# A change to a kernel

A Trainium2 kernel in Tile. Each change is traced through the code before it is run; then its result is given, and at the end why.

## The inputs

From the reference program:

~~~python
D_MODEL = 1024
BATCH = 1
SEQ = 512
DEPTH = 2
DEC_BATCH = 8
DEC_SEQ = 16
PAST_LEN = 256
CHUNK = 64
N_PREV_CHUNKS = 8
WINDOW = N_PREV_CHUNKS * CHUNK
BAND = (N_PREV_CHUNKS + 1) * CHUNK
N_HEADS = 8
HEAD_DIM = 64
ATTN_W = N_HEADS * HEAD_DIM
CONV_W = 512
CONV_K = 3
REL_CLIP = 128
N_REL = 2 * REL_CLIP + 1
D_FF = 2816
EPS = 1e-6
NEG_INF = -1e30
IN_COLS = 3 * CONV_W + 3 * ATTN_W + 2 * D_MODEL
kernel_name = "hybrid_shortconv_chunkband_macaron_step"
_drawn_inputs = setup_inputs
def setup_inputs(seed: int = 0) -> dict:
    key = jax.random.key(seed)
    ks = jax.random.split(key, 24)
    f32 = jnp.float32
    kv_rows = min(WINDOW, PAST_LEN)
    def nrm(k, shape, scale):
        return jax.random.normal(k, shape, f32) * scale
    def gain(k, shape):
        return 1.0 + 0.02 * jax.random.normal(k, shape, f32)
    return {
        "x_prompt": nrm(ks[0], (BATCH, SEQ, D_MODEL), 1.0),
        "x_sample": nrm(ks[1], (DEC_BATCH, DEC_SEQ, D_MODEL), 1.0),
        "cache_k": nrm(ks[2], (DEPTH, DEC_BATCH, kv_rows, N_HEADS, HEAD_DIM), 1.0),
        "cache_v": nrm(ks[3], (DEPTH, DEC_BATCH, kv_rows, N_HEADS, HEAD_DIM), 1.0),
        "state_conv": nrm(ks[4], (DEPTH, DEC_BATCH, CONV_K - 1, CONV_W), 1.0),
        "norm_ffn1": gain(ks[5], (DEPTH, D_MODEL)),
        "w_ffn1_gu": nrm(ks[6], (DEPTH, D_MODEL, 2 * D_FF), D_MODEL ** -0.5),
        "w_ffn1_down": nrm(ks[7], (DEPTH, D_FF, D_MODEL), D_FF ** -0.5),
        "norm_mix": gain(ks[8], (DEPTH, D_MODEL)),
        "w_in": nrm(ks[9], (DEPTH, D_MODEL, IN_COLS), D_MODEL ** -0.5),
        "b_gate": nrm(ks[10], (DEPTH, 2 * D_MODEL), 0.02),
        "w_conv": nrm(ks[11], (DEPTH, CONV_K, CONV_W), CONV_K ** -0.5),
        "rel_bias": nrm(ks[12], (DEPTH, N_HEADS, N_REL), 0.1),
        "w_conv_out": nrm(ks[13], (DEPTH, CONV_W, D_MODEL), CONV_W ** -0.5),
        "w_attn_out": nrm(ks[14], (DEPTH, ATTN_W, D_MODEL), ATTN_W ** -0.5),
        "w_o": nrm(ks[15], (DEPTH, D_MODEL, D_MODEL), D_MODEL ** -0.5),
        "norm_ffn2": gain(ks[16], (DEPTH, D_MODEL)),
        "w_ffn2_gu": nrm(ks[17], (DEPTH, D_MODEL, 2 * D_FF), D_MODEL ** -0.5),
        "w_ffn2_down": nrm(ks[18], (DEPTH, D_FF, D_MODEL), D_FF ** -0.5),
        "norm_final": gain(ks[19], (D_MODEL,)),
    }
def setup_inputs(seed=0):
    import zlib
    import numpy as np
    out = dict(_drawn_inputs(seed))
    spreads = {}
    factors = {'norm_ffn1': 3.304,
     'b_gate': 29.241,
     'rel_bias': 20.466,
     'norm_ffn2': 5.412,
     'norm_final': 8.049}
    for name, (base, spread) in spreads.items():
        noise = np.random.default_rng([zlib.crc32(name.encode()), seed]).standard_normal(out[name].shape)
        drawn = base * np.exp(spread * noise) if base else spread * noise
        out[name] = __import__('jax').numpy.asarray(drawn.astype(out[name].dtype))
    for name, factor in factors.items():
        out[name] = (out[name] * factor).astype(out[name].dtype)
    return out
~~~

## The kernel

This version passes the check below. Parts that the changes do not touch are left out, as marked.

~~~python
from contextlib import ExitStack
import numpy as np
import concourse.bass as bass
import concourse.tile as tile
from concourse import mybir
from concourse._compat import with_exitstack
from concourse.masks import make_identity
F32 = mybir.dt.float32
F32R = mybir.dt.float32r
AF = mybir.ActivationFunctionType
ALU = mybir.AluOpType
PSUM = bass.MemoryType.PSUM
P = 128
D = 1024
L = 2
SEQ = 512
NB = 8
TS = 16
T = SEQ + NB * TS
HT = T // 2
PAST = 256
H = 8
HD = 64
AW = H * HD
CW = 512
FF = 2816
KT = D // P
FT = FF // P
FH = FT // 2
CT = CW // P
CHUNK = 64
CLIP = 128
CH = 1024
EPS = 1e-6
NEG = -1e30
USEG = 2 + TS
NP = KT // 2
NT = T // P
FFNS = {"a0": ((4, 2, 4, 4, 4, 4), 4), "b0": ((2, 4, 4, 4, 8), 0),
        "a1": ((2, 4, 4, 4, 4, 4), 0), "b1": ((2, 4, 4, 4, 5, 3), 0)}
PARTS = slice(0, 3 * P), slice(3 * P, T)
XT4, XN6, XT7, X21, X22, X11, XT5 = range(7)
UW = 2 + SEQ + NB * USEG
O_G1, O_GM, O_G2, O_GF = 0, L * KT, 2 * L * KT, 3 * L * KT
O_BG = O_GF + KT
# ... lines 46 to 51 stand in the diff
    for n in chunks:
        ms = list(range(KT)) if held else []
# ... lines 54 to 60 stand in the diff
        j0 += n
    return out + [("cut", None)] + [("down", [(m, held)]) for m in range(KT)]
def mixer_order():
    mix = lambda *rows: ("mix", rows)
    out = [("v", None)] + [mix(("q", p), ("k", p)) for p in range(AW // P)]
    for c in range(0, CT, 2):
        out += [mix(("C", c + i), ("V", c + i)) for i in range(2)] + [mix(("B", c), ("B", c + 1))]
    gates = [mix(("g", m), ("g", m + 1)) for m in range(0, 2 * KT, 2)]
    out += gates[:2] + [("co", m) for m in range(4)]
    for i, g in enumerate(gates[2:]):
        name, m = ("co", 4 + 2 * i) if i < 2 else ("ao", 2 * i - 4)
        out += [g, (name, m), (name, m + 1)]
    return out + [("o", m) for m in range(KT)]
def kinds():
    out = []
    def plain(n):
        out.extend([8] * (n // 8) + [n % 8] * (n % 8 > 0))
    def ffn(name):
        held = 0
        for what, a in ffn_order(name):
            if what == "gu":
                plain(held)
                held = 0
                out.append("gu")
            elif what == "std":
                held += 2 * KT
# ... lines 87 to 92 stand in the diff
    for l in range(L):
        ffn(f"a{l}")
        held = 0
        for what, _ in mixer_order():
            if what == "mix":
                plain(held)
                held = 0
                out.append("mix")
            else:
                held += {"v": KT * AW // P, "o": KT}.get(what, CT)
        plain(held)
        ffn(f"b{l}")
    return out
def two(ps):
    return ps[:, :, :HT]
def halves(t):
    return t.rearrange("p (a b) -> p a b", a=2)
@with_exitstack
def trunk(ctx: ExitStack, tc: tile.TileContext, xin, wst, small, pbias, samplebias, kcache, vcache,
          yout, ko, vo, co):
    nc = tc.nc
    PE, DVE, ACT, POOL, SP = nc.tensor, nc.vector, nc.scalar, nc.gpsimd, nc.sync
    cp = ctx.enter_context(tc.tile_pool(name="cp", bufs=1))
    xp = ctx.enter_context(tc.tile_pool(name="xp", bufs=1))
    hp = ctx.enter_context(tc.tile_pool(name="hp", bufs=KT))
    wp = ctx.enter_context(tc.tile_pool(name="wp", bufs=3))
    tp = ctx.enter_context(tc.tile_pool(name="tp", bufs=4))
    sp = ctx.enter_context(tc.tile_pool(name="sp", bufs=2))
    ps = ExitStack()
    banks = {}
    def layout(name, pairs):
        ps.close()
        banks.clear()
        for tag, n in (("acc", 2 * pairs), ("pr", 4 - 4 * pairs), ("att", 4)):
            if n:
                banks[tag] = ps.enter_context(
                    tc.tile_pool(name=f"{tag}{name}", bufs=n, space=PSUM, reuse_waits="tile"))
    ORDERED = {mybir.EngineType.PE, mybir.EngineType.DVE, mybir.EngineType.Activation}
    def acc(name):
        return banks["acc"].tile([P, 2, 512], F32, tag="acc", name=name)
    def att(name):
        return banks["att"].tile([P, 512], F32, tag="att", name=name)
# ... lines 135 to 138 left out
    def split(hi, lo, src):
        ACT.copy(hi, src)
        DVE.tensor_tensor(out=lo, in0=src, in1=hi.bitcast(F32), op=ALU.subtract)
    slabs, n = [], 0
    for kind in kinds():
        if kind in ("gu", "mix"):
            slabs += [(kind, n, i) for i in range(4)]
            n += 2
        else:
            slabs.append(("plain", n, kind * P))
# ... lines 149 to 152 left out
    def load(i):
        while len(raws) <= i:
            n = len(raws)
            raw = wp.tile([P, CH], F32, tag="raw", name=f"raw{n}", bufs=3)
# ... lines 157 to 160 left out
        DVE.tensor_tensor(out=out, in0=a, in1=b, op=ALU.add)
    h1, h2 = slice(0, CH // 2), slice(CH // 2, CH)
    whole = slice(0, CH)
    sources = {}
    def source(i):
        if i >= len(slabs):
            return None
        if i not in sources:
            kind, n, arg = slabs[i]
            ra = load(n)
            if kind == "plain":
                sources[i] = [(ra, slice(0, arg))]
            elif arg == 0:
                sources[i] = [(ra, whole)]
            else:
                rb = load(n + 1)
                if arg == 1 and kind == "gu":
                    st = sums[n] = pool[0].tile([P, CH], F32, tag="s65", name=f"s65_{n}", bufs=1)
# ... lines 179 to 181 left out
                elif arg == 1:
                    flush()
                    st = sums[n] = spool[0].tile([P, CH // 2], F32, tag="s6", name=f"s6_{n}", bufs=1)
# ... lines 185 to 188 left out
                elif arg == 2:
                    if kind == "gu":
# ... lines 191 to 197 left out
    def prep(i):
        if i < len(ready) or i >= len(slabs):
            return
        assert i == len(ready)
        parts = source(i)
        hi = wp.tile([P, CH], F32R, tag="whi", name=f"whi{i}", bufs=3)
        lo = wp.tile([P, CH], F32R, tag="wlo", name=f"wlo{i}", bufs=3)
        ready.append((hi, lo))
        o = 0
        for src, c in parts:
            d = slice(o, o + c.stop - c.start)
            o = d.stop
            ACT.copy(hi[:, d], src[:, c])
            pending.append((lo[:, d], src[:, c], hi[:, d]))
    def flush():
        for lo, src, hi in pending:
            DVE.tensor_tensor(out=lo, in0=src, in1=hi.bitcast(F32), op=ALU.subtract)
        pending.clear()
    used = [0]
    def slab(hold=False):
        flush()
        i = used[0]
        used[0] += 1
        while len(ready) < min(i + 2, len(slabs)):
            prep(len(ready))
            flush()
        prep(i + 2)
        if not hold:
            flush()
        return ready[i], slabs[i]
    def ahead():
        source(len(ready))
    def begin():
        prep(used[0] + 2)
    def quiet():
        used[0] += 1
        return ready[used[0] - 1]
# ... lines 235 to 237 left out
    class Tiles:
        def __init__(self):
            self.cur = None
            self.at = self.n = 0
        def take(self):
            if self.at == self.n:
                self.cur, (kind, _, width) = slab(hold[0])
                assert kind == "plain"
                self.at, self.n = 0, width // P
            j = self.at
            self.at += 1
            return tuple(c[:, j * P : (j + 1) * P] for c in self.cur)
    tiles = Tiles()
    def soon():
        return tc.high_priority(offset=300)
    def steps(ps, ops, at=()):
        n = len(ops)
        for k, (xh, xl) in enumerate(ops):
# ... lines 256 to 263 left out
    def product(ps, ops, at=()):
        for _ in steps(ps, ops, at):
            pass
    def block(ps, s, half, ops, ks, start, stop):
        for kp in ks:
            w = [z[:, (half * NP + kp) * P : (half * NP + kp + 1) * P] for z in s]
            xh, xl = ops(kp)
# ... lines 271 to 283 left out
    POOL.tensor_scalar(out=less, in0=sm[:, O_GM : O_GM + L * KT], scalar1=-1.0, scalar2=None, op0=ALU.mult)
# ... lines 285 to 288 left out
            raws.append(wp.tile([P, CH], F32, tag="raw", name="raw0", bufs=3))
# ... lines 290 to 292 left out
    def norm(name, goff, ssum):
        out = []
        for k in range(KT):
            g = sm[:, goff + k : goff + k + 1]
            hi = hp.tile([P, T], F32R, tag="hhi", name=f"hhi{name}_{k}")
            lo = hp.tile([P, T], F32R, tag="hlo", name=f"hlo{name}_{k}")
# ... lines 299 to 323 left out
    class Stats:
        def __init__(self, name):
            self.name = name
            self.s = sp.tile([P, NT], F32, tag="nrms", name=f"nrms{name}", bufs=3)
            self.r = sp.tile([P, NT], F32, tag="ninv", name=f"ninv{name}", bufs=2)
# ... lines 329 to 343 left out
        DVE.tensor_tensor(out=halves(out), in0=two(ps), in1=halves(rr), op=ALU.mult)
    class Expand(Stats):
        def __init__(self, fp, name, goff, prev):
            super().__init__(name)
            self.fp, self.goff, self.prev = fp, goff, prev
            self.ssum = fp.tile([P, T], F32, tag="ssum", name=f"ssum{name}", bufs=1)
            self.rho = fp.tile([P, T], F32, tag="rho", name=f"rho{name}", bufs=1)
            self.ops, self.late = [], []
            self.sq = self.rest = self.rr = None
            self.known = False
        def final(self, m, square=True):
            kp, odd = divmod(m, 2)
            n = f"{self.name}_{kp}"
            if not odd:
                self.E = self.fp.tile([P, 3, HT], F32, name=f"xe{n}", tag="even", bufs=1)
                hi = self.fp.tile([P, 7, HT], F32R, name=f"xhi{n}", tag=f"xhi{kp}")
                lo = self.fp.tile([P, 7, HT], F32R, name=f"xlo{n}", tag=f"xlo{kp}")
                self.ops.append((hi, lo))
            else:
                O = self.fp.tile([P, 5, HT], F32, name=f"xo{n}", tag="odd", bufs=1)
            E = self.E
            hi, lo = self.ops[kp]
# ... lines 366 to 369 left out
            B = O[:, 3:5] if odd else E[:, 0:3:2]
# ... lines 371 to 380 left out
            else:
# ... lines 382 to 389 left out
                def rest():
                    ACT.copy(hi[:, 0:3], O[:, 0:3])
                    self.late.append((lo[:, 0:3], O[:, 0:3], hi[:, 0:3]))
                    if end:
                        self.flush()
# ... lines 395 to 401 left out
        def flush(self):
            for lo, src, hi in self.late:
                DVE.tensor_tensor(out=lo, in0=src, in1=hi.bitcast(F32), op=ALU.subtract)
            self.late.clear()
# ... lines 406 to 443 left out
    def opening(fp, name, goff, n, put, tails):
        ACT.copy(early, epst)
        ex = Expand(fp, name, goff, None)
        h = []
        whi, wlo = (wp.tile([P, CH], F32R, tag=f"w{t}", name=f"w{t}0", bufs=3) for t in ("hi", "lo"))
        ready.append((whi, wlo))
        for k in range(KT):
            g = sm[:, goff + k : goff + k + 1]
            hi = hp.tile([P, T], F32R, tag="hhi", name=f"hhi{name}_{k}")
            lo = hp.tile([P, T], F32R, tag="hlo", name=f"hlo{name}_{k}")
            ACT.activation(hi, x[k], AF.Copy, scale=g)
            c = slice(k * P, (k + 2) * P)
            if k % 2 == 0:
                ACT.copy(whi[:, c], raws[0][:, c])
            DVE.scalar_tensor_tensor(out=lo, in0=x[k], scalar=g, in1=hi.bitcast(F32),
                                     op0=ALU.mult, op1=ALU.subtract)
            if k % 2 == 0:
                DVE.tensor_tensor(out=wlo[:, c], in0=raws[0][:, c], in1=whi[:, c].bitcast(F32),
                                  op=ALU.subtract)
            h.append((hi, lo))
        flush()
        made = {2: (0, 1), 3: (2, 3), 4: (4,), 5: (5, 6), 6: (7,)}
        us, gs, ps = [], [], []
        def out(i):
            j, up = divmod(i, 2)
            if not up:
# ... lines 470 to 473 left out
                else:
                    ACT.copy(halves(gs[j]), two(ps[i]))
                return
            u = tmp(f"u{name}_{j}") if j > 1 else sp.tile([P, T], F32, tag="rr", name=f"u{name}_{j}", bufs=2)
            us.append(u)
            if j:
                scaled(u, ps[i], ex.rho)
                DVE.tensor_tensor(out=u, in0=u, in1=gs[j], op=ALU.mult)
            else:
                ACT.copy(halves(u), two(ps[i]))
        def begun():
            ex.total(att(f"nps{name}"))
            ex.root()
            ex.diagonal()
        at = {2: {4: begun}, 3: {1: lambda: ex.spread([att(f"nbc{name}_{a}")[:, :HT] for a in range(2)])}}
        for i in range(2 * n):
            ps.append(acc(f"po{name}_{i}"))
            product(ps[i], h, at.get(i, {}))
            if i > 1:
                out(i - 1)
            if i == 0:
                for k in range(KT):
# ... lines 496 to 499 left out
                    if k == 4:
                        flush()
            if i == 1:
                continue
            if i == 3:
                g, u = gs[0], us[0]
                DVE.tensor_tensor(out=g, in0=g, in1=ex.rho, op=ALU.mult)
                ACT.activation(g, g, AF.Silu)
                DVE.tensor_tensor(out=u, in0=u, in1=ex.rho, op=ALU.mult)
            flush()
            for m in made.get(i, ()):
                ex.final(m, False)
            if i == 3:
                DVE.tensor_tensor(out=u, in0=u, in1=g, op=ALU.mult)
            if i == max(made):
                ex.rest()
        ahead()
        begin()
        out(2 * n - 1)
        def parts(j, u):
            hi = hp.tile([P, T], F32R, tag="hhi", name=f"ahi{name}_{j}")
            lo = hp.tile([P, T], F32R, tag="hlo", name=f"alo{name}_{j}")
            split(hi, lo, u)
            put(j, (hi, lo))
        for j in sorted(range(n), key=lambda j: j < 2):
            tails.append(lambda j=j: parts(j, us[j]))
        ex.rest = None
        return ex
    def seven(n, bank, X, c1, u2, c5, first, second, third, last):
        def new(i):
            return bank(f"m{i}{n}")[:, :HT]
        def mul(ps, s, half, x, start):
            for ks in (range(NP // 2), range(NP // 2, NP)):
                block(ps, s, half, x, ks, start, True)
                yield
# ... lines 535 to 538 left out
        yield from mul(pa, s, 0, X["11"], True)
        with soon():
            ACT.copy(c1, pa)
        pb = new("b")
        yield from mul(pb, s, 1, X["21"], True)
        with soon():
            first(pb)
        s = weights()
        yield from mul(pa, s, 0, X["N6"], False)
        with soon():
            ACT.copy(u2, pa)
        pc = new("c")
        yield from mul(pc, s, 1, X["T5"], True)
        with soon():
            ACT.copy(c5, pc)
        s = weights()
        yield from mul(pa, s, 0, X["T7"], False)
        with soon():
            second(pa)
        yield from mul(pc, s, 1, X["22"], False)
        with soon():
            third(pc)
        s = weights()
# ... lines 562 to 577 stand in the diff
            s0, s1 = quiet(), quiet()
            mul(pa, s0, 0, X11, every, True, True)
            ACT.copy(c1, pa)
            if ex.rest:
                ex.rest()
            flush()
            if new:
                add(ex.ssum, ex.ssum, ex.sq6)
                ex.add()
            for t in tails[:2]:
                t()
            mul(pc, s1, 1, XT5, every, True, True)
            ACT.copy(c5, pc)
            if new:
                mul(pb, s0, 1, X21, most, True, True)
                mul(pa, s1, 0, XN6, most, False, True)
                mul(pb, s0, 1, X21, end, True, True)
                mul(pa, s1, 0, XN6, end, False, True)
            else:
                mul(pa, s1, 0, XN6, every, False, True)
                mul(pb, s0, 1, X21, every, True, True)
            ACT.copy(u2, pa)
            add(u[:, t1], pb, c1)
            for t in tails[2:]:
                t()
            tails.clear()
            s2 = quiet()
            prep(len(ready))
            flush()
            def third():
                mul(pc, s2, 1, X22, every, False, True)
                add(u[:, t2], pc, u2)
            if new:
                third()
                ex.total(acc(f"nps{n}")[:, 0])
                ex.root()
                ex.diagonal()
                prep(len(ready))
            mul(pa, s2, 0, XT7, every, False, True)
            add(g[:, t2], pa, c5)
            flush()
            if new:
                nbc = acc(f"nbc{n}")
                ex.spread([nbc[:, a, :HT] for a in range(2)])
            DVE.tensor_tensor(out=g[:, t2], in0=g[:, t2], in1=rho[:, t2], op=ALU.mult)
            if not new:
                third()
                prep(len(ready))
                flush()
            s3 = slab(True)[0]
        else:
            s0 = quiet()
            mul(pa, s0, 0, X11, every, True, True)
            ACT.copy(c1, pa)
            prep(used[0] + 1)
# ... lines 633 to 638 stand in the diff
            s1 = slab(True)[0]
            flush()
            mul(pa, s1, 0, XN6, every, False, True)
            ACT.copy(u2, pa)
            mul(pc, s1, 1, XT5, every, True, True)
            ACT.copy(c5, pc)
            s2 = slab(True)[0]
            mul(pa, s2, 0, XT7, every, False, True)
            add(g[:, t2], pa, c5)
            DVE.tensor_tensor(out=g[:, t2], in0=g[:, t2], in1=rho[:, t2], op=ALU.mult)
            flush()
            ahead()
            mul(pc, s2, 1, X22, every, False, True)
            add(u[:, t2], pc, u2)
            s3 = slab(True)[0]
            ahead()
        mul(pa, s3, 0, XT4, every, False, True)
        DVE.tensor_tensor(out=g[:, t1], in0=pa, in1=rho[:, t1], op=ALU.mult)
        ACT.activation(g, g, AF.Silu, scale=-1.0)
        flush()
# ... lines 659 to 676 stand in the diff
        hold[0] = True
        if plain:
            ex = opening(fp, name, goff, plain, act.__setitem__, tails)
        for what, a in ffn_order(name):
            if what in ("std", "cut"):
# ... lines 682 to 688 stand in the diff
                for t in tails:
                    t()
                tails.clear()
            if after is not None and js[0] == last:
                nxt = nxt or after()
            if end and js[0] == last:
                nxt.all([act[j] for j in js])
                break
            for m, js in a:
                pd = acc(f"pd{name}_{js[0]}_{m}")
                product(pd, [act[j] for j in js])
                done = nxt and m == KT - 1
                if nxt:
                    nxt.weights(m)
                DVE.scalar_tensor_tensor(out=halves(x[m]), in0=two(pd), scalar=0.5,
                                         in1=halves(x[m]), op0=ALU.mult, op1=ALU.add)
                if not done:
                    flush()
                if nxt:
                    nxt.final(m)
        hold[0] = False
        if not nxt:
            flush()
        return nxt
    def mixer(l, after):
        with tc.tile_pool(name=f"yp{l}", bufs=1, reuse_waits="tile") as yp, \
             tc.tile_pool(name=f"op{l}", bufs=1, reuse_waits="tile") as op:
# ... lines 716 to 722 left out
            t1, t2 = slice(0, HT), slice(HT, T)
            cs = st.caps[:, t1], st.caps[:, t2], op.tile([P, HT], F32, name=f"c5{l}")
            gates = {}
            def sigmoid(g, m, scale=1.0):
                bg = O_BG + l * 2 * KT + m
                ACT.activation(g, g, AF.Sigmoid, bias=sm[:, bg : bg + 1], scale=scale)
            layout(f"a{l}", 0)
            with tc.tile_pool(name=f"mp{l}", bufs=2, reuse_waits="tile") as mp:
                cn = mp.tile([P, CT, 2 * (1 + NB)], F32, name=f"cn{l}", bufs=1)
                rr2 = mp.tile([P, T], F32, name=f"rr2{l}", bufs=1)
                def pair(n, *given):
                    return seven(f"{l}_{n}", pr, ops.X, *cs, *given)
                def upper(u):
                    return lambda pb: add(u[:, t1], pb, cs[0]), lambda pc: add(u[:, t2], pc, cs[1])
                def lower(g, scale=-1.0):
                    def by(c, src):
                        DVE.scalar_tensor_tensor(out=g[:, c], in0=src, scalar=scale, in1=rr[:, c],
                                                 op0=ALU.mult, op1=ALU.mult)
                    def second(pa):
                        add(g[:, t2], pa, cs[2])
                        by(t2, g[:, t2])
                    return second, lambda pa: by(t1, pa)
                def both(n, u, g, third, last, scale=-1.0):
                    (up1, up2), (lo2, lo1) = upper(u), lower(g, scale)
# ... lines 747 to 752 left out
                    return pair(n, up1, lo2, end1, end2)
                def gate_pair(m):
                    u, g = gates[m], gates[m + 1] = tmp(f"g{l}_{m}"), tmp(f"g{l}_{m + 1}")
                    def third():
                        DVE.tensor_tensor(out=u, in0=u, in1=rr, op=ALU.mult)
                        sigmoid(u, m)
                    return both(f"g{m}", u, g, third, lambda: sigmoid(g, m + 1))
                def others():
                    DVE.tensor_tensor(out=rr2, in0=rr, in1=rr, op=ALU.mult)
                    for c in range(0, CT, 2):
                        for i in range(c, c + 2):
                            yield from conv(l, i, pair, upper, cs[2], rr2, cn, ycs[i])
                        u, g = tmp(f"b{l}_{c}"), tmp(f"b{l}_{c + 1}")
                        def third():
                            DVE.tensor_tensor(out=u, in0=u, in1=rr, op=ALU.mult)
                            DVE.tensor_tensor(out=ycs[c], in0=ycs[c], in1=u, op=ALU.mult)
                        def last():
                            DVE.tensor_tensor(out=ycs[c + 1], in0=ycs[c + 1], in1=g, op=ALU.mult)
                        yield from both(f"b{c}", u, g, third, last)
                    POOL.dma_start(co[l], cn)
                    yield from gate_pair(0)
                with tc.manual_schedule(engines={mybir.EngineType.PE}):
                    attention(l, h, st, stats, ops, mp, yas, ycp, both, others())
            layout(f"g{l}", 1)
            with tc.tile_pool(name=f"gp{l}", bufs=1, reuse_waits="tile") as gp, \
                 tc.manual_schedule(engines=ORDERED):
                hold[0] = True
                mo = outputs(l, gp, ops.X, st, cs, ycs, yas, sigmoid, gates)
        ex = after(st)
        with tc.manual_schedule(engines=ORDERED):
            hold[0] = True
            for m in range(KT):
                po = acc(f"po{l}_{m}")
                product(po, mo)
                ex.weights(m)
                DVE.tensor_tensor(out=halves(x[m]), in0=two(po), in1=halves(x[m]), op=ALU.add)
                if m < KT - 1:
                    flush()
                ex.final(m)
        return ex
    class Operands:
        def __init__(self, l, pool, h, first, second):
            self.l, self.h = l, h
            self.ts = [tuple(pool.tile([P, 3, HT], F32R, name=f"t{i}{l}_{kp}") for i in ("hi", "lo"))
                       for kp in range(NP)]
            self.a = [halves(z) for z in first]
            self.b = [halves(second[kp % len(second)]) for kp in range(NP)]
            t1, t2 = slice(0, HT), slice(HT, T)
            of_h = lambda odd, c: lambda kp: tuple(z[:, c] for z in h[2 * kp + odd])
            made = lambda i: lambda kp: tuple(z[:, i] for z in self.ts[kp])
            self.X = {"11": of_h(0, t1), "T5": of_h(0, t2), "21": of_h(1, t1), "22": of_h(1, t2),
                      "N6": made(0), "T7": made(1), "T4": made(2)}
        def gains(self, kp):
            e, o = (O_GM + self.l * KT + k for k in (2 * kp, 2 * kp + 1))
# ... lines 807 to 809 left out
        def parts(self, hi, lo, z):
            ACT.copy(hi, z)
            DVE.tensor_tensor(out=lo, in0=z, in1=hi.bitcast(F32), op=ALU.subtract)
# ... lines 813 to 819 left out
        def late(self, kp):
            a, b = self.a[kp], self.b[kp]
            _, go, no = self.gains(kp)
# ... lines 823 to 827 left out
    def outputs(l, gp, X, st, cs, ycs, yas, sigmoid, gates):
        rr, t1, t2 = st.rr, slice(0, HT), slice(HT, T)
        spare = [gp.tile([P, 2, T], F32, name=f"mm{l}_{i}") for i in range(2)]
        mm = ycs + [spare[i // 2][:, i % 2] for i in range(CT)]
        X11, X21, X22, XN6, XT5, XT7, XT4 = (X[i] for i in ("11", "21", "22", "N6", "T5", "T7", "T4"))
        c1, u2, c5 = cs
        every = range(NP)
        def gate_pair(m, then=None):
# ... lines 836 to 838 left out
            s0 = quiet()
# ... lines 840 to 847 left out
            s1 = slab(True)[0]
# ... lines 849 to 853 left out
            s2 = slab(True)[0]
# ... lines 855 to 861 left out
            s3 = slab(True)[0]
# ... lines 863 to 868 left out
        def parts(pool, tag, name, src):
            hi, lo = (pool.tile([P, T], F32R, tag=f"{tag}{i}", name=f"{name}{i}") for i in ("hi", "lo"))
            split(hi, lo, src)
            return hi, lo
# ... lines 873 to 885 left out
        def take(y, name, srcs):
            for c, src in enumerate(srcs):
                y.append(parts(gp, f"y{c}", f"{name}{l}_{c}", src))
# ... lines 889 to 902 left out
    def attention(l, h, norms, stats, ops, mp, yas, ycp, both, others):
# ... lines 904 to 906 left out
        NQ = SEQ // P
# ... lines 908 to 925 left out
        def work():
# ... lines 927 to 935 left out
        for c in range(KT // 2):
            wh, wl = chunk()
            for kk in range(2):
                if (c, kk) in ((2, 0), (3, 1)):
                    stats[c - 2]()
                xh, xl = h[2 * c + kk]
# ... lines 942 to 952 left out
        for make, kp in ((ops.early, 0), (ops.early, 1), (ops.early, 2), (ops.late, 0), (ops.early, 3),
                         (ops.late, 1), (ops.late, 2), (ops.late, 3)):
            make(kp)
        for i, _ in enumerate(qk(0)):
# ... lines 957 to 994 left out
        def weigh(hh, s, st):
            parts = [(offs[i], (i + 1) * P) for i in range(NQ)]
# ... lines 997 to 1000 left out
        def values(p):
            pt = [mp.tile([P, offs[-1] + SEQ], F32, name=f"pt{l}_{2 * p + e}", tag="pt") for e in range(2)]
            at = [sum(P * (NQ - i) for i in range(j)) for j in range(NQ)]
# ... lines 1004 to 1042 left out
        held, ptx = {}, [None]
        def sscores(b):
# ... lines 1045 to 1053 left out
            rows = slice(b * TS, (b + 1) * TS)
# ... lines 1055 to 1125 left out
    def conv(l, c, pair, upper, c5, rr2, cn, y):
        n = f"{l}_{c}"
        t1, t2 = slice(0, HT), slice(HT, T)
# ... lines 1129 to 1132 left out
        first, half = upper(ct)
# ... lines 1134 to 1155 left out
    class Final:
        def __init__(self):
            self.st = Stats("f")
            self.ssum = [pool[0].tile([P, c.stop - c.start], F32, tag=t, name=f"fsum{a}", bufs=1)
                         for a, (c, t) in enumerate(zip(PARTS, ("ssum", "rho")))]
        def all(self, ops):
            ws = [[tiles.take() for _ in ops] for m in range(KT)]
            flush()
            rr = sp.tile([P, PARTS[0].stop], F32, tag="rr", name="frr", bufs=2)
            A, B = PARTS
            for m in range(KT):
                self.product(0, m, ops, ws[m])
                self.take(0, m, m < KT - 1)
            ends = self.ssum[0], self.sq
            for m in range(KT):
                self.product(1, m, ops, ws[m])
                if m == 1:
                    self.ps = att("npsf0")[:, : A.stop // P]
                    for b in range(A.stop // P):
                        for i, z in enumerate(ends):
                            PE.matmul(self.ps[:, b : b + 1], z[:, b * P : (b + 1) * P], ones[:, 0:1],
                                      start=i == 0, stop=i == 1)
                    self.root(0)
                if m == 4:
                    ACT.copy(rr, self.spread(0))
                if m == 5:
                    self.ps = acc("npsf1")[:, :, 0]
# ... lines 1183 to 1185 left out
                self.take(1, m, m < 4)
                if m == 2:
                    self.turn(0)
                for k in {5: (0,), 6: (1, 2)}.get(m, ()):
                    self.out(k, A, rr)
            self.add(self.sq, False, True)
            self.root(1)
            for k in range(3, 6):
                self.out(k, A, rr)
            self.turn(1)
            for k in range(6, KT):
                self.out(k, A, rr)
            ps = self.spread(1)
            for k in range(KT):
                self.out(k, B, ps)
        def product(self, a, m, ops, ws):
            n = PARTS[a].stop - PARTS[a].start
            self.pd = att(f"pdf{a}_{m}")[:, :n]
            for k, ((xh, xl), (wh, wl)) in enumerate(zip(ops, ws)):
                for j, (w, z) in enumerate(((wh, xh), (wh, xl), (wl, xh))):
                    PE.matmul(self.pd, w, z[:, PARTS[a]], start=k == 0 and j == 0,
                              stop=k == len(ops) - 1 and j == 2)
        def take(self, a, m, added):
            xm = x[m][:, PARTS[a]]
            DVE.scalar_tensor_tensor(out=xm, in0=self.pd, scalar=0.5, in1=xm, op0=ALU.mult, op1=ALU.add)
            self.sq = self.ssum[a] if m == 0 else tmp(f"sqf{a}_{m}")[:, : xm.shape[1]]
            ACT.activation(self.sq, xm, AF.Square)
            if m and added:
                add(self.ssum[a], self.ssum[a], self.sq)
        def add(self, z, start=False, stop=False):
            for b in range(2):
                PE.matmul(self.ps[:, b : b + 1], z[:, b * P : (b + 1) * P], ones[:, 0:1],
                          start=start, stop=stop)
        def root(self, a):
            cs = slice(PARTS[a].start // P, PARTS[a].stop // P)
            ACT.activation(self.st.s[:, cs], self.ps, AF.Sqrt,
                           bias=epst[:, 0:1], scale=1.0 / D)
        def turn(self, a):
            cs = slice(PARTS[a].start // P, PARTS[a].stop // P)
            DVE.reciprocal(self.st.r[:, cs], self.st.s[:, cs])
            self.st.turn(self.ssum[a], self.st.r[:, cs])
        def spread(self, a):
            ps = att(f"nbcf{a}")[:, : PARTS[a].stop - PARTS[a].start]
            PE.matmul(ps, ones, self.ssum[a], start=True, stop=True)
            return ps
        def out(self, k, c, rr):
            DVE.scalar_tensor_tensor(out=x[k][:, c], in0=x[k][:, c], scalar=sm[:, O_GF + k : O_GF + k + 1],
                                     in1=rr, op0=ALU.mult, op1=ALU.mult)
            (ACT if c == PARTS[1] and k % 2 else SP).dma_start(yout[:, k, c], x[k][:, c])
    fp = ExitStack()
    def open_pool(name):
        pool[0] = fp.enter_context(tc.tile_pool(name=name, bufs=1, reuse_waits="tile"))
    layout("f", 1)
    for l in range(L):
        if l == 0:
            open_pool("fp")
# ... lines 1242 to 1244 left out
        fp.close()
        def after(st):
            open_pool(f"fp{l}")
            return Expand(pool[0], f"b{l}", O_G2 + l * KT, st)
        ex = mixer(l, after)
# ... lines 1250 to 1255 left out
    fp.close()
    ps.close()
def _cols(w):
    k, m = w.shape
    return w.reshape(k // P, P, m // P, P).transpose(2, 0, 1, 3)
def _stream(i):
    def chunks(tiles):
        if not tiles:
            return np.zeros((0, P, CH), np.float32)
        t = np.concatenate([z.reshape(-1, P, P) for z in tiles])
        t = np.concatenate([t, np.zeros((-len(t) % 8, P, P), t.dtype)])
        return t.reshape(-1, 8, P, P).transpose(0, 2, 1, 3).reshape(-1, P, CH)
    out = []
    for l in range(L):
        def ffn(name, gu, down):
            g, u = _cols(gu[:, :FF]), _cols(gu[:, FF:])
            d = _cols(down)
            parts, held = [], []
            for what, a in ffn_order(name):
                if what == "gu":
                    if held:
                        parts.append(chunks(held))
                    held = []
                    parts.append(chunks([z[a][o::2] for z in (u, g) for o in range(2)]))
                elif what == "std":
                    held += [g[a], u[a]]
# ... lines 1282 to 1287 stand in the diff
        out.append(ffn(f"a{l}", i["w_ffn1_gu"][l], i["w_ffn1_down"][l]))
        w = i["w_in"][l]
        B, C, V, q, k, v, g = np.split(w, np.cumsum([CW, CW, CW, AW, AW, AW]), axis=1)
        q, k = _cols(q), _cols(k)
        rows = {"q": q, "k": k, "B": _cols(B), "C": _cols(C), "V": _cols(V), "g": _cols(g),
                "co": _cols(i["w_conv_out"][l]), "ao": _cols(i["w_attn_out"][l]), "o": _cols(i["w_o"][l])}
        held = []
        for what, m in mixer_order():
            if what == "v":
                out.append(v.reshape(KT // 2, 2, P, AW).transpose(0, 2, 1, 3).reshape(-1, P, CH))
            elif what == "mix":
                out.append(chunks(held))
                held = []
                out.append(chunks([rows[name][a][o::2] for name, a in m for o in range(2)]))
            else:
                held.append(rows[what][m])
        out.append(chunks(held))
        out.append(ffn(f"b{l}", i["w_ffn2_gu"][l], i["w_ffn2_down"][l]))
    return np.concatenate(out)
def _layout(inputs):
    i = {n: np.asarray(a) for n, a in inputs.items()}
    tok = np.concatenate([i["x_prompt"].reshape(SEQ, D), i["x_sample"].reshape(NB * TS, D)])
    xin = tok.T.reshape(KT, P, T).transpose(1, 0, 2)
    def cols(a):
# ... lines 1312 to 1360 left out
~~~

## The check

Each version is built for the chip and then run in the instruction-level simulator with its race detector on. The run must end, and the outputs must be finite and agree with the reference within bounds. A version can fail by a data race, a semaphore race, a deadlock, NaN or inf, wrong values, a read of memory that it has not written, or a refusal by the build. The simulator fills memory that was never written with NaN and refuses most reads of bytes that still belong to an earlier tile. Tile gives a tile its slot at its first write; tiles of one tag take their slots in the order in which the code first writes them, while other ready work may be reordered; a deadlock over slots is found when the kernel is built.

## Change 1, to the kernel above

~~~diff
--- before.py
+++ after.py
@@ -46,6 +46,15 @@
 O_WC = O_BG + L * 2 * KT
 O_ST = O_WC + L * 3 * CT
 NSM = O_ST + L * CT * NB * 2
+def chunk_at(name, j):
+    at = 0
+    for n in FFNS[name][0]:
+        if j < at + n:
+            return at, n
+        at += n
+def by_seven(name, j):
+    at, n = chunk_at(name, j)
+    return n == 4 and at >= FFNS[name][1] and at + n < FT
 def ffn_order(name):
     chunks, plain = FFNS[name]
     out, held, j0 = [], [], 0
@@ -54,7 +63,10 @@
         step = max(2, -(-KT // n))
         for j in range(j0, j0 + n):
             out.append(("std" if j < plain else "gu", j))
-            if ms:
+            if ms and by_seven(name, held[0]):
+                out.append(("rows", (ms[:4], held)))
+                ms = ms[4:]
+            elif ms:
                 out.append(("down", [(m, held) for m in ms[:step]]))
                 ms = ms[step:]
         held = list(range(j0, j0 + n))
@@ -87,6 +99,10 @@
             elif what == "cut":
                 plain(held)
                 held = 0
+            elif what == "rows":
+                plain(held)
+                held = 0
+                out.append("gu")
             else:
                 held += sum(len(js) for _, js in a)
         plain(held)
@@ -562,16 +578,17 @@
         yield from mul(pa, s, 0, X["T4"], False)
         with soon():
             last(pa)
-    def gate_up(fp, n, ex, first, turned, tails, put, j):
+    def gate_up(fp, n, ex, first, turned, tails, put, j, pair, later):
         pa, pb, pc = (att(f"p{i}{n}")[:, :HT] for i in "abc")
         def cap(name):
-            return fp.tile([P, HT], F32, tag="cap", name=f"{name}{n}", bufs=4)
+            return fp.tile([P, 2, HT], F32, tag="cap", name=f"{name}{n}", bufs=5)
         def mul(ps, s, half, x, ks, start, stop):
             block(ps, s, half, lambda kp: tuple(z[:, x] for z in ex.ops[kp]), ks, start, stop)
         every, most, end = range(NP), range(NP - 1), range(NP - 1, NP)
         g, u = tmp(f"g{n}"), tmp(f"u{n}")
         t1, t2 = slice(0, HT), slice(HT, T)
-        c1, u2, c5 = (cap(f"{i}_") for i in ("c1", "u2", "c5"))
+        c1, u2 = (z[:, i] for i, z in enumerate([cap("c1_")] * 2))
+        c5 = cap("c5_")[:, 0]
         rho = ex.rho
         if first:
             new = not ex.known
@@ -633,6 +650,9 @@
             for t in tails:
                 t()
             tails.clear()
+            for t in later:
+                t()
+            later.clear()
             flush()
             mul(pb, s0, 1, X21, every, True, True)
             add(u[:, t1], pb, c1)
@@ -659,18 +679,118 @@
         def tail():
             begin()
             DVE.tensor_tensor(out=g, in0=g, in1=rho, op=ALU.mult)
-            DVE.tensor_tensor(out=u, in0=u, in1=g, op=ALU.mult)
-            flush()
             hi = hp.tile([P, T], F32R, tag="hhi", name=f"ahi{n}")
             lo = hp.tile([P, T], F32R, tag="hlo", name=f"alo{n}")
-            split(hi, lo, u)
+            if pair:
+                pair.product(n, u, g, hi, lo)
+            else:
+                DVE.tensor_tensor(out=u, in0=u, in1=g, op=ALU.mult)
+                flush()
+                split(hi, lo, u)
             put(j, (hi, lo))
             ahead()
         tails.append(tail)
         if first and turned:
             tails.append(ex.inverse)
+    class Pair:
+        def __init__(self, fp, name, i, later):
+            self.fp, self.name, self.i, self.later = fp, f"{name}_{i}", i % 4 // 2, later
+            self.E = None
+        def parts(self, hi, lo, z):
+            ACT.copy(hi, z)
+            DVE.tensor_tensor(out=lo, in0=z, in1=hi.bitcast(F32), op=ALU.subtract)
+        def product(self, n, u, g, hi, lo):
+            odd = self.E is not None
+            if not odd:
+                E = self.E = self.fp.tile([P, 3, HT], F32, name=f"de{n}", tag="even", bufs=1)
+                DVE.tensor_tensor(out=E[:, 0:3:2], in0=halves(u), in1=halves(g), op=ALU.mult)
+                DVE.tensor_tensor(out=E[:, 1], in0=E[:, 0], in1=E[:, 2], op=ALU.subtract)
+                flush()
+                self.parts(halves(hi), halves(lo), E[:, 0:2])
+            else:
+                O = self.O = self.fp.tile([P, 5, HT], F32, name=f"do{n}", tag="odd", bufs=1)
+                DVE.tensor_tensor(out=O[:, 3:5], in0=halves(u), in1=halves(g), op=ALU.mult)
+                flush()
+                self.parts(halves(hi), halves(lo), O[:, 3:5])
+                self.later.append(self.rest)
+            (self.odd if odd else self.even)(hi, lo)
+        def even(self, hi, lo):
+            self.X = {X11: (hi[:, :HT], lo[:, :HT]), XT5: (hi[:, HT:], lo[:, HT:])}
+        def odd(self, hi, lo):
+            self.X.update({X21: (hi[:, :HT], lo[:, :HT]), X22: (hi[:, HT:], lo[:, HT:])})
+        def rest(self):
+            E, O = self.E, self.O
+            for o, a, b in ((XN6, E[:, 1], O[:, 4]), (XT4, O[:, XN6], O[:, 3])):
+                DVE.scalar_tensor_tensor(out=O[:, o], in0=a, scalar=-1.0, in1=b,
+                                         op0=ALU.mult, op1=ALU.subtract)
+            DVE.tensor_tensor(out=O[:, XT7], in0=O[:, 4], in1=E[:, 2], op=ALU.subtract)
+            hi, lo = (hp.tile([P, T], F32R, tag=f"h{i}", name=f"t{i}{self.name}") for i in ("hi", "lo"))
+            self.parts(halves(hi), halves(lo), O[:, 1:3])
+            th, tl = (self.fp.tile([P, HT], F32R, tag=f"t4{i}{self.i}", name=f"t4{i}{self.name}", bufs=1)
+                      for i in ("hi", "lo"))
+            self.parts(th, tl, O[:, 0])
+            self.X.update({XN6: (hi[:, :HT], lo[:, :HT]), XT7: (hi[:, HT:], lo[:, HT:]), XT4: (th, tl)})
+    def down_rows(fp, n, ms, pairs, tails):
+        A, B = acc(f"da{n}"), acc(f"db{n}")
+        C = [att(f"dc{n}_{u}")[:, :HT] for u in range(2)]
+        banks2 = lambda z: [z[:, u, :HT] for u in range(2)]
+        t1, t2 = slice(0, HT), slice(HT, T)
+        def mul(ps, s, half, x, start):
+            for u in range(2):
+                for i, pair in enumerate(pairs):
+                    kp = half * NP + 2 * u + i
+                    w = [z[:, kp * P : (kp + 1) * P] for z in s]
+                    xh, xl = pair.X[x]
+                    for j, (a, b) in enumerate(((w[0], xh), (w[0], xl), (w[1], xh))):
+                        PE.matmul(ps[u], a, b, start=start and i == 0 and j == 0,
+                                  stop=i == 1 and j == 2, skip_group_check=True)
+        def stage(name, src, scale=0.5):
+            z = fp.tile([P, 2, HT], F32, tag="cap", name=f"{name}{n}", bufs=5)
+            if isinstance(src, list):
+                for u in range(2):
+                    ACT.activation(z[:, u], src[u], AF.Copy, scale=scale)
+            else:
+                ACT.activation(z, two(src), AF.Copy, scale=scale)
+            return z
+        def send(z, r, c):
+            for u in range(2):
+                POOL.dma_start(x[ms[2 * u + r]][:, c], z[:, u], accum_op=ALU.add)
+        def take(src, r, c, scale=0.5):
+            for u in range(2):
+                xs = x[ms[2 * u + r]][:, c]
+                DVE.scalar_tensor_tensor(out=xs, in0=src[u], scalar=scale, in1=xs, op0=ALU.mult, op1=ALU.add)
+        s0 = quiet()
+        mul(banks2(A), s0, 0, X11, True)
+        send(stage("c1_", A), 0, t1)
+        prep(used[0] + 1)
+        for t in tails:
+            t()
+        tails.clear()
+        flush()
+        mul(banks2(B), s0, 1, X21, True)
+        send(stage("p2_", B), 0, t1)
+        s1 = slab(True)[0]
+        flush()
+        mul(banks2(A), s1, 0, XN6, False)
+        u2 = stage("u2_", A)
+        mul(C, s1, 1, XT5, True)
+        c5 = stage("c5_", C)
+        s2 = slab(True)[0]
+        mul(banks2(A), s2, 0, XT7, False)
+        take(banks2(A), 1, t2)
+        send(c5, 1, t2)
+        flush()
+        ahead()
+        mul(C, s2, 1, X22, False)
+        take(C, 0, t2)
+        send(u2, 0, t2)
+        s3 = slab(True)[0]
+        ahead()
+        mul(banks2(A), s3, 0, XT4, False)
+        send(stage("c4_", A, -0.5), 1, t1)
+        flush()
     def ffn(name, fp, ex, goff, after, end=False):
-        act, tails = {}, []
+        act, tails, later, pairs = {}, [], [], {}
         nxt = None
         chunks, plain = FFNS[name]
         last = FT - chunks[-1]
@@ -682,7 +802,17 @@
                 continue
             if what == "gu":
                 turned = after is not None and not end
-                gate_up(fp, f"{name}_{a}", ex, a == plain, turned, tails, act.__setitem__, a)
+                pair = None
+                if by_seven(name, a):
+                    i, odd = divmod(a - chunk_at(name, a)[0], 2)
+                    if not odd:
+                        pairs[a] = Pair(fp, f"{name}_{a}", i, later)
+                    pair = pairs[a - odd]
+                gate_up(fp, f"{name}_{a}", ex, a == plain, turned, tails, act.__setitem__, a, pair, later)
+                continue
+            if what == "rows":
+                ms, js = a
+                down_rows(fp, f"{name}_{js[0]}_{ms[0]}", ms, [pairs[j] for j in js[::2]], tails)
                 continue
             js = a[0][1]
             if js[0] == last or len(a) * len(js) >= KT:
@@ -1282,6 +1412,12 @@
                 elif what == "cut":
                     parts.append(chunks(held))
                     held = []
+                elif what == "rows":
+                    parts.append(chunks(held))
+                    held = []
+                    ms, js = a
+                    parts.append(chunks([d[m][js[0] + o : js[-1] + 1 : 2] for r in range(2)
+                                         for o in range(2) for m in ms[r::2]]))
                 else:
                     held += [d[m][js[0] : js[-1] + 1] for m, js in a]
             return np.concatenate(parts + [chunks(held)])
~~~

### Trace

1. Hunks in order.
 - `chunk_at` and `by_seven` choose the four-wide chunks that lie past the plain ones and before the last.
 - `ffn_order` emits `("rows", (ms[:4], held))` for those chunks.
 - `kinds` counts a rows entry as one "gu" group, which is four slabs over two raw chunks.
 - `gate_up` takes `pair` and `later`. Tag `cap` goes from 4 x [P, HT] to 5 x [P, 2, HT], and c1 and u2 share one tile.
 - The else branch of `gate_up` runs `later` after `tails`.
 - `tail` calls `pair.product`. `Pair` writes tags even, odd, hhi, hlo and new t4hi0/1 and t4lo0/1. `down_rows` uses two acc tiles, two att banks, `cap`, and accumulating DMAs on POOL into x.
 - `ffn` dispatches, and `_stream` packs the down tiles.

2. Schedule by hand. a0 is (4,2,4,4,4,4) with plain 4. Chunks start at 0, 4, 6, 10, 14, 18. Seven applies at 6, 10 and 14; 18+4 = 22 is not below FT = 22. With held = 6..9, gu 10 is followed by rows m 0..3, gu 11 by rows m 4..7, and then `ms` is empty. b0's last chunk of 8 and b1's chunk of 5 also give two rows after their first two gu entries. All eight m are covered. `kinds` and `_stream` both flush the held tiles and add one group at the same place, so slab numbers agree.

3. Weight packing. `d[m][js[0] + o : js[-1] + 1 : 2]` runs r, then o, then m in `ms[r::2]`, two tiles each. That is 2*2*2*2 = 16 tiles, two chunks of 8. Within a raw chunk the index is o*4 + 2u + i. `kp = half * NP + 2 * u + i` with NP = 4 matches. Pair 0 holds j0 and j0+1, pair 1 holds j0+2 and j0+3, so the even tiles are j0 and j0+2, as o = 0 packs. The indices agree.

4. Are all seven operands written before rows reads them? a0's tail runs in gu a1. a1's tail and `rest` run in gu a2, a2's tail in gu a3, and a3's tail and second `rest` in gu b0 before its rows. `for t in later: t()` closes it. A rest queued by the tail inside the second rows runs in the next gu, before its own rows.

5. Does hhi (8 slots) cycle? First writes run a0, a1, r1, a2, a3, r2, then b0 (tail in rows 1), b1 (tail in rows 2). That is eight. The ninth, the rest of (b0, b1), is written in gu b2, after rows 2 has been coded, so a0's slot is released by earlier reads. With held = 4,5 before a seven chunk there are two fewer live tiles. It closes with no slack. Tags even and odd (bufs=1): each `rest` precedes the next pair's E write, so they close.

6. Slab lookahead. On entry used = U and `ready` has U+2 entries. After `quiet`, `prep(used[0] + 1)` makes U+2; the tail's `begin` may make U+3, which takes U's whi slot while `mul(banks2(B), s0, 1, X21, True)` is still to come. Can it deadlock? ACT waits for that PE block. The block reads hi and lo of slab U, already made, and X21, already made, and fills B, whose slot's earlier reader is coded before. Nothing in it waits behind the ACT copy. `assert i == len(ready)` holds: the next slab call finds U+3 present, and the one after makes U+4.

7. PSUM. A and B take the two acc tiles of two banks, and C takes two of the four att banks. `start=start and i == 0 and j == 0` clears one whole bank per u, and each u has its own bank, so no other open group is cleared. Later passes with start False add onto set bits, as the Trainium skill's PSUM page states.

8. Accumulating DMAs. `POOL.dma_start(x[...], z[:, u], accum_op=ALU.add)` goes SBUF to SBUF on GpSimd, the engine that the Trainium skill's DMA page requires for accumulate. That page warns that two accumulates on the same bytes lose an addition unless the second waits. Here c1 and p2 both hit row 0, t1, and c5 hits row 1, t2 just after the DVE `take`. All name the tile x[m], so Tile's access tracking inserts the waits. `cap` has 5 slots, and their readers depend on nothing later.

9. Space. `cap` grows from 4*1280 = 5120 to 5*2560 = 12800 bytes; t4 adds 4*1280 = 5120. That is 12800 bytes per partition in all. Tile allocations are partly left out, so the total cannot be formed.

10. The arithmetic, with E0 = X11, E2 = X12, O3 = X21, O4 = X22. `E[:, 1]` gives T5 = X11 - X12. `rest` gives N6 = -(X11 - X12) - X22 = X12 - X11 - X22, T4 = -N6 - X21 = X22 - X12 + X11 - X21, and T7 = X22 - X12. The slab sums are on lines left out, but the printed uses constrain them. In `gate_up`, row 0 is u: u[t1] = pb + c1 and u[t2] = pc + u2. Row 1 is g: g[t2] = pa + c5, g[t1] = pa. Then `ACT.activation(g, g, AF.Silu, scale=-1.0)` acts on both halves. So does the stream produce row 1 negated in both halves?

11. Test with sums that contain only additions: A11 on X11, (A11+A21+A22) on N6, (A11+A21) on T7, (A21+A22) on T5, A22 on T4.
 - After T7 plus c5, A11 gets X11 + (X12 - X11 - X22) + (X22 - X12) = 0.
 - A21 gets (X12 - X11 - X22) + (X22 - X12) + (X11 - X12) = -X12.
 - A22 gets (X12 - X11 - X22) + (X11 - X12) = -X22.
 - So pa + c5 = -(A21 X12 + A22 X22), the negated row 1, t2.
 - Adding A22 T4 to pa without c5 gives -(A21 X11 + A22 X21), also negated.
 
 This agrees with the Silu scale and with `lower(g, scale=-1.0)` in the mixer, which applies -1 to both t1 and t2. Rows uses the same "gu" slab kind.

12. What does `down_rows` do with the signs? Row 0 wants +0.5: c1, p2, u2 and `take(C, 0, t2)` all have it. Row 1, t1 has `stage("c4_", A, -0.5)`, correct. Row 1, t2 has `take(banks2(A), 1, t2)` and `c5 = stage("c5_", C)`, both with the default 0.5. So x[ms[1]] and x[ms[3]] at columns 320..639 receive -0.5 times the down product where +0.5 times it is due. `take` has a `scale` parameter that no printed call sets. No later line flips these bytes.

13. Size of the error: for every seven chunk (4 of 22 FF tiles each, three or four chunks per FFN) half of the output rows lose twice their contribution on tokens 320 to 639, in all four FFNs. The values stay finite, but the residual is changed far beyond rounding.

14. Weighing. The sign mismatch in row 1, t2 follows from the printed algebra on every schedule. A space refusal from the extra 12800 bytes and a slot deadlock with exactly eight hhi tiles would be met earlier but are only possible, and steps 5 and 6 found no cycle. The forecast is a version that builds, runs to its end, and gives finite wrong values.

Verdict before the run: it gives wrong values (chance of passing: 5 in 100).

### Result

The version deadlocked.

~~~text
DeadlockException: Deadlock detected!
Tile raw33_2171 (needed by I-2172, InstDMACopy from kernel.py::174) is waiting for a slot of tag 'raw' of pool 'wp' (bufs=3); all of that tag's slots are held by raw30_1960, raw31_2030, raw32_2104.
Tile t4hia0_8_1_1969 (needed by I-1971, InstTensorCopy from kernel.py::700) is waiting for a slot of tag 't4hi0' of pool 'fp' (bufs=1); all of that tag's slots are held by t4hia0_6_0_1625.
If the tiles on a line above must be live at the same time, raise bufs= for their tag or give some of them another tag.
  line 1478, in kernel: with tile.TileContext(nc) as tc:
~~~

## Trying a fix

The message says that t4hia0_8_1 needs tag t4hi0, whose one slot t4hia0_6_0 holds. The added `ffn` code passes `Pair` an `i` that is already the pair number, 0 or 1, but `Pair` stores `i % 4 // 2`, which is 0 for both. Both pairs of chunk 6 therefore write t4hi0, while `down_rows` reads both pairs' XT4 only after the second `rest`. The slot cannot come free before its next writer, and the wait of raw33 on raw30, raw31 and raw32 is likely a consequence. Here each pair gets its own tag, so `self.i` becomes `i`. Step 12's separate sign fault is mended as well: row 1 at t2 takes -0.5 in both `take` and `c5`.

~~~diff
--- before.py
+++ after.py
@@ -695,5 +695,5 @@
     class Pair:
         def __init__(self, fp, name, i, later):
-            self.fp, self.name, self.i, self.later = fp, f"{name}_{i}", i % 4 // 2, later
+            self.fp, self.name, self.i, self.later = fp, f"{name}_{i}", i, later
             self.E = None
         def parts(self, hi, lo, z):
@@ -775,8 +775,8 @@
         u2 = stage("u2_", A)
         mul(C, s1, 1, XT5, True)
-        c5 = stage("c5_", C)
+        c5 = stage("c5_", C, -0.5)
         s2 = slab(True)[0]
         mul(banks2(A), s2, 0, XT7, False)
-        take(banks2(A), 1, t2)
+        take(banks2(A), 1, t2, -0.5)
         send(c5, 1, t2)
         flush()
~~~

Pair 0 of the next chunk writes t4hi0 only in the gate after both rows entries of the previous chunk, so one slot per pair index suffices. The hhi and hlo count closes at eight. Tags t4hi1 and t4lo1 come into use for the first time and add 2560 bytes per partition, so a space refusal is possible. With -0.5, both parts of row 1 at t2 match the negated sums. Left-out pool lines are the main risk. Chance of passing: 72 in 100.

The patched version passed the check.

The run confirms that the three lines together build and give values within bounds; the patched version was not run on a chip. It cures the fault and gives up nothing of the change, at 2560 more bytes per partition. Neither the index line nor the two sign lines were tested alone. Passing `Pair` the chunk offset instead of the pair number would also serve. That raw33's wait was a consequence rests partly on left-out lines.

## Why change 1 failed

The rule that decides the case is that a slot comes free only after the last reader of its tile. The check's page says that a tile takes its slot at its first write and that a deadlock over slots is found at the build. The message shows the slot of t4hi0 still held by the first pair's tile when the second pair's tile needs it. `mul` in `down_rows` reads the first pair's XT4 for `u` = 1 after the second pair's XT4 for `u` = 0, so neither tile can wait for the other to be done. Before the change there were no t4 tags.

The sign fault has its own rule: a row that the additive sums produce negated must have its sign turned back once before its value counts. The kernel did so through `scale=-1.0` in the Silu, and `down_rows` did so only in `stage("c4_", A, -0.5)`.

On a chip. The build stops while the instructions are being ordered, so no program exists and nothing reaches a chip.

The trace in hindsight. Step 1 went wrong first: it listed "new t4hi0/1 and t4lo0/1" without evaluating `i % 4 // 2` for the values that `ffn` passes.

Step 4 set down both `rest` calls before the rows, and step 5 counted slots for hhi, even and odd, but neither counted the one-slot t4 tags.

Step 9 inherits the error. The failing version has two t4 tags of 1280 bytes, 2560 in all, so its growth is 7680 + 2560 = 10240 bytes, not 12800. The patched version has the four tags that step 9 counted.

Step 6 asked whether the copy into slab U's whi slot could deadlock, but no step asked the same of the copy into `th`. Step 14's "found no cycle" therefore rested on an incomplete list of tags, and its forecast of a version that builds was wrong.

The sign fault of steps 10 to 13 follows from the printed algebra but was not reached in the failing run. The patched version passes with -0.5 in both places, which agrees with those steps, though no run had the index line without the sign lines.

To carry over. When a change builds a pool tag from an index expression, evaluate it with the values the caller really passes, then count the tiles live at once under each resulting tag against its `bufs`, up to the last reader.
